# A change to a kernel

A Trainium2 kernel in raw Bass. Each change is traced through the code before it is run; then its result is given, and at the end why.

## The inputs

From the reference program:

~~~python
D_MODEL = 1024
BATCH = 1
SEQ = 128
DEPTH = 2
DEC_BATCH = 1
DEC_SEQ = 512
PAST_LEN = 128
GRID_W = 64
N_MIXERS = 2
N_DA = (DEPTH + 1) // 2
N_ML = DEPTH // 2
DA_HEADS = 8
DA_DK = 64
DA_DV = 2 * DA_DK
DA_QK = DA_HEADS * 2 * DA_DK
DA_V = DA_HEADS * DA_DV
ML_HEADS = 4
ML_DK = D_MODEL // 2 // ML_HEADS
ML_DV = D_MODEL // ML_HEADS
ML_QK = ML_HEADS * ML_DK
ML_V = ML_HEADS * ML_DV
ML_GATES = 2 * 2 * ML_HEADS
ML_IN = 2 * ML_QK + 2 * ML_V + ML_GATES
ML_CHUNK = 64
CONV_W = 3
D_FF = 2816
Q_BLOCK = 128
ROPE_THETA = 10000.0
ALPHA = (2 * DEPTH) ** 0.25
BETA = (8 * DEPTH) ** -0.25
EPS = 1e-5
kernel_name = 'hybrid_diffattn_mlstm_dit_step'
~~~

The reference program's inputs, by name, type and shape:

~~~text
x_prompt: float32 [1, 128, 1024]
x_sample: float32 [1, 512, 1024]
c: float32 [1, 1024]
cache_k: float32 [1, 1, 128, 8, 2, 64]
cache_v: float32 [1, 1, 128, 8, 128]
state_C: float32 [1, 1, 2, 4, 128, 256]
state_n: float32 [1, 1, 2, 4, 128]
state_m: float32 [1, 1, 2, 4]
c_ctx: float32 [1024]
ada_w: float32 [2, 1024, 6144]
ada_b: float32 [2, 6144]
ln_g: float32 [2, 2, 1024]
ln_b: float32 [2, 2, 1024]
da_w_qkv: float32 [1, 1024, 3072]
da_lam: float32 [1, 4, 64]
da_subln: float32 [1, 128]
da_w_o: float32 [1, 1024, 1024]
ml_w_in: float32 [1, 1024, 3088]
ml_conv_w: float32 [1, 3, 1024]
ml_conv_b: float32 [1, 1024]
ml_b_gate: float32 [1, 16]
ml_norm_w: float32 [1, 4, 256]
ml_w_out: float32 [1, 1024, 1024]
ffn_w_up: float32 [2, 1024, 5632]
ffn_conv_w: float32 [2, 3, 5632]
ffn_conv_b: float32 [2, 5632]
ffn_w_down: float32 [2, 2816, 1024]
~~~

## The kernel

This version passes the check below. Parts that the changes do not touch are left out, as marked.

~~~python
import math
from contextlib import ExitStack
import numpy as np
import concourse.bass as bass
from concourse import mybir
F32 = mybir.dt.float32
F32R = mybir.dt.float32r
ALU = mybir.AluOpType
ACT = mybir.ActivationFunctionType
AX = mybir.AxisListType
P = 128
D = 1024
KT = D // P
CTX, LAT = 128, 512
PAST = 128
C0, L0 = 1, CTX + 2
TP = 644
HALF = TP // 2
DFF = 2816
GH = DFF // P // 2
WMAX = GH * P
DA_HEADS, DK = 8, 64
ML_HEADS, MDK, MDV = 4, 128, 256
GRID_W = 64
DEPTH = 2
ALPHA = (2 * DEPTH) ** 0.25
EPS = 1e-5
LAM_INIT = 0.8 - 0.6 * math.exp(-0.3 * 0)
QSCALE = DK ** -0.5
KSCALE = MDK ** -0.5
NMOD = 6 * KT
AS = KT
NA = DEPTH * NMOD // AS
BUILD = 3
V_ADAB = 0
V_LNG = V_ADAB + DEPTH * NMOD
V_LNB = V_LNG + DEPTH * 2 * KT
V_FCW = V_LNB + DEPTH * 2 * KT
V_FCB = V_FCW + DEPTH * 2 * 3 * 2 * GH
V_MCW = V_FCB + DEPTH * 2 * 2 * GH
V_MCB = V_MCW + 3 * KT
V_SUB = V_MCB + KT
V_MNW = V_SUB + 1
V_N0 = V_MNW + KT
V_M0 = V_N0 + 2 * ML_HEADS
V_BG = V_M0 + 2 * ML_HEADS
V_LAM = V_BG + 16
V_COND = V_LAM + 4 * DK
NV = V_COND + 2 * KT
U_QKV = 0
U_WO = U_QKV + 3 * DA_HEADS
U_FFN0 = U_WO + KT
U_MLIN = U_FFN0 + 2 * (2 * GH + KT)
U_MLOUT = U_MLIN + 6 * ML_HEADS
U_FFN1 = U_MLOUT + KT
U_END = U_FFN1 + 2 * (2 * GH + KT)
MCOP = 3 * DA_HEADS + 4 * GH
PIECES = ((0, 0, L0 - 1, 0, 0), (0, L0 - 1, HALF, L0 - 1, 1), (1, 0, HALF, HALF, 1))
SPANS = ((C0, C0 + CTX, 0), (L0, L0 + LAT, 1))
def hybrid_step(nc, a, o):
    ctx = ExitStack()
    with ctx:
        def sb(name, shape, dt=F32, scope=ctx):
            return scope.enter_context(nc.sbuf_tensor(name, shape, dt))
        def ps(name, shape, scope=ctx):
            return scope.enter_context(nc.psum_tensor(name, shape, F32))
        def sem(name):
            return ctx.enter_context(nc.semaphore(name))
        X = sb("X", [P, KT, TP])
        Hh = sb("Hh", [P, KT, TP], F32R)
        Hl = sb("Hl", [P, KT, TP], F32R)
        wraw = [sb(f"wraw{k}", [P, WMAX]) for k in range(2)]
        whi = [sb(f"whi{k}", [P, WMAX], F32R) for k in range(2)]
        wlo = [sb(f"wlo{k}", [P, WMAX], F32R) for k in range(2)]
# ... lines 75 to 77 left out
        mean_w = sb("mean_w", [P, P])
        cond = sb("cond", [P, KT, 2])
        mods = sb("mods", [P, DEPTH * NMOD, 2])
        la = sb("la", [P, KT, 2])
        lb = sb("lb", [P, KT, 2])
        xa = sb("xa", [P, KT])
        xb = sb("xb", [P, KT])
        nst = sb("nst", [P, 2, ML_HEADS])
        mst = sb("mst", [P, 2, ML_HEADS])
        sx = sb("sx", [P, TP + 2])
        ss = sb("ss", [P, TP])
        rs = sb("rs", [P, 2, HALF])
        h32t = sb("h32t", [P, 2, TP])
        h32 = [h32t[:, k, :] for k in range(2)]
        with ExitStack() as s:
            sq = sb("sq", [P, KT, TP], F32, s)
        with ExitStack() as s:
            Gh = sb("Gh", [P, GH, TP], F32R, s)
            Gl = sb("Gl", [P, GH, TP], F32R, s)
            fus = [sb(f"fus{k}", [P, TP + 2], F32, s) for k in range(2)]
            fcv = [sb(f"fcv{k}", [P, TP], F32, s) for k in range(2)]
            fsg = sb("fsg", [P, TP], F32, s)
            fpr = sb("fpr", [P, TP], F32, s)
        with ExitStack() as s:
            awr = [sb(f"awr{k}", [P, 2, 512], F32, s) for k in range(AS)]
            ahi = [sb(f"ahi{k}", [P, 2, 512], F32R, s) for k in range(AS // 2)]
            alo = [sb(f"alo{k}", [P, 2, 512], F32R, s) for k in range(AS // 2)]
# ... lines 105 to 107 left out
        with ExitStack() as s:
# ... lines 109 to 112 left out
            KW = TP - 2 + PAST
# ... lines 114 to 145 left out
            c0 = sb("c0", [P, 2, MDV], F32, s)
# ... lines 147 to 158 left out
            gt = sb("gt", [P, 5, 16], F32, s)
# ... lines 160 to 168 left out
        pj = [ps(f"pj{k}", [P, 2, 512]) for k in range(1)]
        with ExitStack() as s:
            pj.append(ps("pj1", [P, 2, 512], s))
            st_mu = ps("st_mu", [P, 2, 512], s)
            st_va = ps("st_va", [P, 2, 512], s)
# ... lines 174 to 188 left out
        w_hi, w_lo = sem("w_hi"), sem("w_lo")
        tile_done = sem("tile_done")
        pj_copied = sem("pj_copied")
        pj_added = sem("pj_added")
# ... lines 193 to 197 left out
        cond_hi, cond_ready, ones_ready = sem("cond_hi"), sem("cond_ready"), sem("ones_ready")
        h32_ready, h_hi, h_ready = sem("h32_ready"), sem("h_hi"), sem("h_ready")
        o_ready, x_ready = sem("o_ready"), sem("x_ready")
        sx_ready, mu_done, d_ready, sq_ready, ss_ready, va_done, sd_ready = (
            sem(n) for n in ("sx_ready", "mu_done", "d_ready", "sq_ready", "ss_ready", "va_done", "sd_ready"))
        conv_ready, silu_ready, prod_ready, g_hi, g_ready = (
            sem(n) for n in ("conv_ready", "silu_ready", "prod_ready", "g_hi", "g_ready"))
        out_done, y_ready = sem("out_done"), sem("y_ready")
# ... lines 206 to 227 left out
        def loop(eng, n, body):
            with eng.Fori(0, n) as i:
                body(i)
# ... lines 231 to 243 left out
                def body(i):
                    for k in range(AS):
                        sp.wait_ge(aw_lo[k % 2], AS // 2 * i + k // 2 + 1)
                        sp.dma_start(awr[k][:, :, :].rearrange("p a n -> p (a n)"), w[bass.ds(AS * i + AS + k, 1)].rearrange(
                            "a p n -> p (a n)")).then_inc(aw_landed[k], 16)
                loop(sp, NA - 1, body)
            def load_run(w, base, n, width, at=0):
                def body(i):
                    for k in range(2):
                        load(w[bass.ds(2 * i + k + at, 1)].rearrange("a p n -> p (a n)"), base // 2 + i, k, width)
# ... lines 254 to 285 left out
        def _(pool):
            nc.gpsimd.memset(ones[:, :], 1.0)
            nc.gpsimd.memset(mean_w[:, :], 1.0 / D).then_inc(ones_ready, 1)
            def split_run(base, n, width):
                def body(i):
                    for k in range(2):
                        pool.wait_ge(w_hi, base + 2 * i + k + 1)
                        nc.gpsimd.tensor_tensor(wlo[k][:, 0:width], wraw[k][:, 0:width],
                                                whi[k][:, 0:width].bitcast(F32), ALU.subtract).then_inc(w_lo, 1)
                loop(pool, n // 2, body)
            def modulation(i):
                for k in range(0, AS, 2):
                    pool.wait_ge(aw_hi, AS * i + k + 1)
                    nc.gpsimd.tensor_tensor(alo[k % 4][:, :, :], awr[k][:, :, :], ahi[k % 4][:, :, :].bitcast(F32),
                                            ALU.subtract).then_inc(aw_lo[0], 1)
            loop(pool, NA, modulation)
            def split_ffn(base):
                for half in range(2):
                    b = base + half * (2 * GH + KT)
                    split_run(b + 2 * (1 - half), 2 * GH - 2 * (1 - half), D)
                    split_run(b + 2 * GH, KT, WMAX)
            def output_lo(src, h_inst):
                def body(j):
                    pool.wait_ge(h_hi, KT * h_inst + j + 1)
                    lo, x, hi = (t[:, bass.ds(j, 1), :].rearrange("p a t -> p (a t)") for t in (Hl, src, Hh))
                    nc.gpsimd.tensor_tensor(lo, x, hi.bitcast(F32), ALU.subtract).then_inc(o_ready, 1)
                loop(pool, KT, body)
            def residual(n):
                for j in range(KT):
                    pool.wait_ge(h32_ready, KT * (n + 1) + j + 1)
                    nc.gpsimd.tensor_scalar(X[:, j, :], X[:, j, :], xa[:, j:j + 1], xb[:, j:j + 1], ALU.mult,
                                            ALU.add).then_inc(x_ready, 1)
            split_run(U_QKV, 3 * DA_HEADS + 2, D)
            output_lo(O32, 1)
            split_run(U_WO + 2, KT, D)
            residual(0)
            split_ffn(U_FFN0)
            split_run(U_MLIN, 2, D)
            residual(1)
            split_run(U_MLIN + 2, 6 * ML_HEADS, D)
            output_lo(O32m, 4)
            split_run(U_MLOUT + 2, KT, D)
            residual(2)
            split_ffn(U_FFN1)
        @block.tensor
        def _(pe):
            mm = nc.tensor.matmul
            def tile(pair, k, ks, n_k=KT, src=None, pairs=1, read=None):
                v = 2 * pair + k
                hi, lo = src or (Hh, Hl)
                out = pj[k if pairs == 2 else 0]
                if ks[0] == 0:
                    pe.wait_ge(w_lo, v + 1)
                    if read is None and (not isinstance(v, int) or v > 0):
                        read = (pj_copied, v)
                    if read:
                        pe.wait_ge(*read)
                for j in ks:
                    wh, wl = whi[k][:, j * P:(j + 1) * P], wlo[k][:, j * P:(j + 1) * P]
                    for n, (w, x) in enumerate(((wh, hi), (wh, lo), (wl, hi))):
                        for c in range(2):
                            last = mm(out[:, c, 0:HALF], w, x[:, j, c * HALF:(c + 1) * HALF],
                                      start=(j == 0 and n == 0), stop=(j == n_k - 1 and n == 2))
                if ks[-1] == n_k - 1:
                    last.then_inc(tile_done, 1)
            FULL = range(KT)
            def first_pair(pair, n_k, ready, base, src=None, reads=((), ())):
                for j in range(n_k):
                    pe.wait_ge(ready, base + j + 1)
                    for k in range(2):
                        tile(pair, k, [j], n_k, src, pairs=2, read=reads[k])
# ... lines 357 to 368 left out
                def body(i):
                    for c in range(2):
                        n = 2 * i + c
                        if not isinstance(i, int) or i > 0:
                            pe.wait_ge(row_copied, n - 1)
                        for kp in range(KT // 2):
                            k = KT // 2 * c + kp
                            pe.wait_ge(aw_lo[k % 2], AS // 2 * i + k // 2 + 1)
                            for r in range(2):
                                for part, w in enumerate((ahi[k % 4], alo[k % 4])):
                                    last = mm(prow[c][:, :], condr[:, 2 * kp + r, :], w[:, r, :],
                                              start=(kp + r + part == 0), stop=(kp == KT // 2 - 1 and r + part == 2))
                            last.then_inc(aw_used, 1)
                        if not isinstance(i, int) or n > 0:
                            turn_rows(n - 1, 1 - c)
# ... lines 384 to 386 left out
                    body(i)
                turn_rows(2 * NA - 1, 1)
            def layer_norm_stats(n):
                pe.wait_ge(sx_ready, KT * (n + 1))
                if n:
                    pe.wait_ge(sd_ready, n)
                for c in range(2):
                    last = mm(st_mu[:, c, 0:HALF], mean_w[:, :], sx[:, c * HALF:(c + 1) * HALF], start=True, stop=True)
                last.then_inc(mu_done, 1)
                for c in range(2):
                    pe.wait_ge(ss_ready, 2 * n + c + 1)
                    mm(st_va[:, c, 0:HALF], mean_w[:, :], ss[:, c * HALF:(c + 1) * HALF],
                       start=True, stop=True).then_inc(va_done, 1)
            def ffn(layer, base, h_inst):
                for half in range(2):
                    b = base + half * (2 * GH + KT)
                    def up(i):
                        for k in range(2):
                            tile(b // 2 + i, k, FULL, pairs=2, read=(pj_copied, copied + 2 * i + k - 1))
                    copied, added = 3 * DA_HEADS + (2 * layer + half) * 2 * GH + layer * 6 * ML_HEADS, KT * (1 + 2 * layer + half + layer)
                    pe.wait_ge(pj_added, added + 2)
                    if half == 0:
                        first_pair(b // 2, KT, h_ready, KT * h_inst)
                    else:
                        up(0)
                    with pe.Fori(1, GH) as i:
                        up(i)
                    def down(i):
                        for k in range(2):
                            tile((b + 2 * GH) // 2 + i, k, range(GH), GH, (Gh, Gl), pairs=2, read=(pj_added, added + 2 * i + k + 1))
                    pe.wait_ge(pj_copied, copied + 2 * GH)
                    first_pair((b + 2 * GH) // 2, GH, g_ready, GH * (2 * layer + half), (Gh, Gl))
                    with pe.Fori(1, KT // 2) as i:
                        down(i)
            pe.wait_ge(ones_ready, 1)
# ... lines 422 to 486 left out
            def step(m, par, first=False, last=False):
                h = 2 * m + par
                u = 3 + 9 * h
                n = 2 * m + 1 if par == 0 else 2 * m + 2
                vq = 6 * m + 3 * (par + 1)
                pq = [unit(m, 3 * (par + 1) + c) for c in range(3)]
                lo, hi = range(0, 4), range(4, 8)
                pe.wait_ge(qk_ready, 2 * h + 2)
                scores(5 * h, h, par, 4)
                if not last:
                    tile(*pq[0], lo)
                turn(5 * h, u, 4)
                scores(5 * h + 1, h, par, 0)
                if not last:
                    tile(*pq[0], hi)
                turn(5 * h + 1, u + 1, 0)
                scores(5 * h + 2, h, par, 1)
                values_ctx(h, par)
                if not last:
                    tile(*pq[1], lo)
                turn(5 * h + 2, u + 2, 1)
                scores(5 * h + 3, h, par, 2)
                if not last:
                    swap(vq, u + 3, h32[0])
                    tile(*pq[1], hi)
                e = 0 if last else 1
                turn(5 * h + 3, u + 3 + e, 2)
                scores(5 * h + 4, h, par, 3)
                if not last:
                    tile(*pq[2], lo)
                turn(5 * h + 4, u + 4 + e, 3)
                if not last:
                    swap(vq + 1, u + 6, h32[1])
                values_lat(h, par, u + 4 + e)
                if not last:
                    tile(*pq[2], hi)
                rms(h, u + 5 + 2 * e)
                if not last:
                    turn_v(vq + 2, u + 8)
# ... lines 526 to 635 left out
            def m_head(h):
                def unit(c):
                    return ML0 + 3 * h + c // 2, c % 2
                def mt(c, ks=FULL):
                    tile(*unit(c), ks, read=(pj_copied, MCOP + 6 * h + c))
                u = 2 + 13 * h
                lo, hi = range(0, 4), range(4, 8)
                mt(0)
                rows(u, h, 0)
                mt(1)
                rows(u + 1, h, 1)
                mt(2)
                m_scores(h, 0, 4)
                mt(3)
                m_turn(u + 2, h, 0, 4)
                m_scores(h, 1, 0)
                m_turn_v(u + 3, 0, MCOP + 6 * h + 3)
                m_turn_v(u + 4, 1, MCOP + 6 * h + 4)
                mt(4, lo)
                m_turn(u + 5, h, 1, 0)
                m_scores(h, 2, 1)
                mt(4, hi)
                m_turn(u + 6, h, 2, 1)
                m_scores(h, 3, 2)
                m_values(h, 0, u + 4)
                m_turn_k(u + 7)
                m_values(h, 1, u + 6)
                mt(5, lo)
                m_turn(u + 8, h, 3, 2)
                m_scores(h, 4, 3)
                m_states(u + 9, h)
                mt(5, hi)
                m_turn(u + 10, h, 4, 3)
                m_values(h, 2, u + 10)
                m_sum(u + 11, hO, mo_free, 3 * h + 3)
                m_sum(u + 12, sq2, msq_ready, h + 1)
# ... lines 672 to 682 left out
        def _(act):
            fn = nc.scalar.activation
            def split(pair, k, width=D, guard=True):
                act.wait_ge(w_landed[k], 16 * (pair + 1))
                if guard:
                    act.wait_ge(tile_done, 2 * pair + k - 1)
                nc.scalar.copy(whi[k][:, 0:width], wraw[k][:, 0:width]).then_inc(w_hi, 1)
            def evac(pair, k, dst, pairs=1):
                act.wait_ge(tile_done, 2 * pair + k + 1)
                nc.scalar.copy(dst.rearrange("p (a b) -> p a b", a=2), pj[k if pairs == 2 else 0][:, :, 0:HALF]
                               ).then_inc(pj_copied, 1)
            def h_build(inst, n32):
                for j in range(KT):
                    act.wait_ge(h32_ready, KT * n32 + j + 1)
                    nc.scalar.copy(Hh[:, j, :], h32[j % 2][:, :]).then_inc(h_hi, 1)
            def layer_norm(n):
                for c in range(2):
                    act.wait_ge(d_ready, 2 * n + c + 1)
                    fn(sq[:, :, c * HALF:(c + 1) * HALF], X[:, :, c * HALF:(c + 1) * HALF], ACT.Square).then_inc(sq_ready, 1)
                act.wait_ge(va_done, 2 * n + 2)
                fn(rs[:, :, :], st_va[:, :, 0:HALF], ACT.Sqrt, bias=EPS).then_inc(sd_ready, 1)
            def out_tiles(base, width=D, last_width=D):
                def body(i):
                    for k in range(2):
                        split(base // 2 + i + 1, k, width)
                loop(act, KT // 2 - 1, body)
                if last_width:
                    for k in range(2):
                        split(base // 2 + KT // 2, k, last_width)
            def ffn(layer, base, last=False):
                for half in range(2):
                    b = base + half * (2 * GH + KT)
                    cnt = (2 * layer + half) * GH
                    def body(i, width=D):
                        if not isinstance(i, int) or cnt + i > 0:
                            act.wait_ge(conv_ready, 2 * cnt + 2 * i)
                        evac(b // 2 + i, 0, fus[0][:, 1:TP + 1], pairs=2)
                        split(b // 2 + i + 1, 0, width)
                        evac(b // 2 + i, 1, fus[1][:, 1:TP + 1], pairs=2)
                        split(b // 2 + i + 1, 1, width)
                        act.wait_ge(conv_ready, 2 * cnt + 2 * i + 1)
                        fn(fsg[:, :], fcv[0][:, :], ACT.Silu).then_inc(silu_ready, 1)
                        act.wait_ge(prod_ready, cnt + i + 1)
                        g = Gh[:, bass.ds(i, 1), :].rearrange("p a t -> p (a t)") if not isinstance(i, int) else Gh[:, i, :]
                        nc.scalar.copy(g, fpr[:, :]).then_inc(g_hi, 1)
                    body(0)
                    with act.Fori(1, GH - 1) as i:
                        body(i)
                    body(GH - 1, WMAX)
                    b += 2 * GH
                    out_tiles(b, WMAX, 0 if last and half else D)
            act.wait_ge(vec_in, 16)
            fn(cond[:, :, :].rearrange("p a b -> p (a b)"), vec[:, V_COND:V_COND + 2 * KT], ACT.Silu)
            act.drain()
            nc.scalar.copy(condr[:, :, 0:2], cond[:, :, :]).then_inc(cond_hi, 1)
            def modulation(i, build=False):
                for k in range(AS):
                    act.wait_ge(aw_landed[k], 16 * (i + 1))
# ... lines 741 to 802 left out
            def output_hi(src, done, tiles, per=1):
                for j in tiles:
                    act.wait_ge(done, j // per + 1)
                    nc.scalar.copy(Hh[:, j, :], src[:, j, :]).then_inc(h_hi, 1)
# ... lines 807 to 879 left out
            step(DA_HEADS // 2 - 1, 0)
            step(DA_HEADS // 2 - 1, 1, last=True)
            output_hi(O32, onorm, (KT - 1,))
            out_tiles(U_WO)
            layer_norm(0)
            h_build(2, 1)
            ffn(0, U_FFN0, last=False)
            layer_norm(1)
            h_build(3, 2)
            act.wait_ge(wg_in, 16)
            nc.scalar.copy(wgh[:, :, :], wgf[:, :, :]).then_inc(wgh_ready, 1)
            act.wait_ge(ax_ready, 1)
            fn(lft[:, :], lft[:, :], ACT.Exp, scale=-1.0)
            act.drain()
            fn(lft[:, :], lft[:, :], ACT.Ln, bias=1.0).then_inc(ln_ready, 1)
            def m_exps(n, i):
                act.wait_ge(mm_ready, n + 1)
# ... lines 897 to 912 left out
            def m_head(h):
# ... lines 914 to 982 left out
                act.wait_ge(mt_free, u + 12)
                fn(sq2[:, :, :], hO[:, :, :], ACT.Square).then_inc(msq_ready, 1)
                act.wait_ge(mt_full, u + 13)
                fn(rs[:, :, :], mT[:, :, 0:HALF], ACT.Sqrt, scale=1.0 / MDV, bias=EPS).then_inc(mt_free, 1)
            m_head(0)
            with act.Fori(1, ML_HEADS) as h:
                m_head(h)
            split(U_MLOUT // 2, 1)
            output_hi(O32m, mout_done, range(KT), per=2)
            out_tiles(U_MLOUT)
            layer_norm(2)
            h_build(5, 3)
            ffn(1, U_FFN1, last=True)
            layer_norm(3)
        @block.vector
        def _(dve):
            tt, ts, stt = nc.vector.tensor_tensor, nc.vector.tensor_scalar, nc.vector.scalar_tensor_tensor
            def col(i, n=1):
                return vec[:, bass.ds(i, n)] if not isinstance(i, int) else vec[:, i:i + n]
            def add_bias(pm, t0, t1):
                b = vec[:, V_ADAB + t0:V_ADAB + t1]
                tt(mods[:, t0:t1, :], pm[:, t0:t1, :], b[:, :, None].to_broadcast([P, t1 - t0, 2]), ALU.add)
# ... lines 1005 to 1032 left out
            def mod(layer, which):
                at = layer * NMOD + which * KT
                return mods[:, at:at + KT, :]
            def coefficients(ln, shift=None, scale=None):
                at = (2 * ln[0] + ln[1]) * KT
                g, b = vec[:, V_LNG + at:V_LNG + at + KT], vec[:, V_LNB + at:V_LNB + at + KT]
                if shift is None:
                    ts(xa[:, :], g, 1.0, None, ALU.mult)
                    ts(xb[:, :], b, 1.0, None, ALU.mult)
                    dve.drain()
                    return
                ts(xa[:, :], g, ALPHA, None, ALU.mult)
                ts(xb[:, :], b, ALPHA, None, ALU.mult)
                ts(la[:, :, :], scale, 1.0, None, ALU.add)
                dve.drain()
                tt(lb[:, :, :], la[:, :, :], b[:, :, None].to_broadcast([P, KT, 2]), ALU.mult)
                dve.drain()
                tt(lb[:, :, :], lb[:, :, :], shift, ALU.add)
                tt(la[:, :, :], la[:, :, :], g[:, :, None].to_broadcast([P, KT, 2]), ALU.mult)
                dve.drain()
            def clear_pads(t):
                nc.vector.memset(t[:, 0:C0], 0.0)
                nc.vector.memset(t[:, C0 + CTX:L0], 0.0)
                nc.vector.memset(t[:, L0 + LAT:TP], 0.0)
            def h_build(inst):
                for k in range(2):
                    clear_pads(h32[k])
                dve.drain()
                def lo(j):
                    dve.wait_ge(h_hi, KT * inst + j + 1)
                    tt(Hl[:, j, :], h32[j % 2][:, :], Hh[:, j, :].bitcast(F32), ALU.subtract).then_inc(h_ready, 1)
                for j in range(KT):
                    if j >= 2:
                        lo(j - 2)
                    dve.drain()
                    for t0, t1, m in SPANS:
                        last = ts(h32[j % 2][:, t0:t1], X[:, j, t0:t1], la[:, j, m:m + 1], lb[:, j, m:m + 1],
                                  ALU.mult, ALU.add)
                    last.then_inc(h32_ready, 1)
                lo(KT - 2)
                lo(KT - 1)
            def gated(base, gate, pairs_of, acc, n):
                if acc:
                    nc.vector.memset(sx[:, :], 0.0)
                    dve.drain()
                def body(i):
                    for k in range(2):
                        dve.wait_ge(tile_done, base + 2 * i + k + 1)
                        for bank, c0, c1, at, m in PIECES:
                            x = X[:, bass.ds(2 * i + k, 1), at:at + c1 - c0].rearrange("p a t -> p (a t)")
                            gt = mods[:, bass.ds(gate + 2 * i + k, 1), m]
                            last = stt(out=x, in0=pj[k][:, bank, c0:c1], scalar=gt, in1=x, op0=ALU.mult, op1=ALU.add)
                        last.then_inc(pj_added, 1)
                        dve.drain()
                        if acc:
                            tt(sx[:, 0:TP], sx[:, 0:TP], X[:, bass.ds(2 * i + k, 1), :].rearrange("p a t -> p (a t)"),
                               ALU.add).then_inc(sx_ready, 1)
                            dve.drain()
                loop(dve, KT // 2, body)
            def layer_norm(n):
                dve.wait_ge(mu_done, n + 1)
                for c in range(2):
                    x = X[:, :, c * HALF:(c + 1) * HALF]
                    tt(x, x, st_mu[:, c:c + 1, 0:HALF].to_broadcast([P, KT, HALF]), ALU.subtract).then_inc(d_ready, 1)
                for c in range(2):
                    dve.wait_ge(sq_ready, 2 * n + c + 1)
                    nc.vector.tensor_reduce(ss[:, c * HALF:(c + 1) * HALF], sq[:, :, c * HALF:(c + 1) * HALF].rearrange(
                        "p j t -> p t j"), AX.X, ALU.add).then_inc(ss_ready, 1)
                dve.wait_ge(sd_ready, n + 1)
                nc.vector.reciprocal(rs[:, :, :], rs[:, :, :])
                dve.drain()
                for c in range(2):
                    x = X[:, :, c * HALF:(c + 1) * HALF]
                    tt(x, x, rs[:, c:c + 1, :].to_broadcast([P, KT, HALF]), ALU.mult)
                dve.drain()
            def ffn(layer, base):
                for k in range(2):
                    nc.vector.memset(fus[k][:, 0:1], 0.0)
                    nc.vector.memset(fus[k][:, TP + 1:TP + 2], 0.0)
                dve.drain()
                for half in range(2):
                    b = base + half * (2 * GH + KT)
                    cnt = (2 * layer + half) * GH
                    w0 = V_FCW + (2 * layer + half) * 3 * 2 * GH
                    b0 = V_FCB + (2 * layer + half) * 2 * GH
                    copied = 3 * DA_HEADS + layer * 6 * ML_HEADS + 2 * cnt
                    def body(i):
                        for k in range(2):
                            f, c = fus[k], fcv[k]
                            dve.wait_ge(pj_copied, copied + 2 * i + k + 1)
                            tap = [col(w0 + 2 * GH * t + 2 * i + k) for t in range(3)]
                            ts(c[:, :], f[:, 1:TP + 1], tap[1], col(b0 + 2 * i + k), ALU.mult, ALU.add)
                            dve.drain()
                            stt(out=c[:, :], in0=f[:, 0:TP], scalar=tap[0], in1=c[:, :], op0=ALU.mult, op1=ALU.add)
                            dve.drain()
                            stt(out=c[:, :], in0=f[:, 2:TP + 2], scalar=tap[2], in1=c[:, :], op0=ALU.mult,
                                op1=ALU.add).then_inc(conv_ready, 1)
                        dve.drain()
                        dve.wait_ge(silu_ready, cnt + i + 1)
                        tt(fpr[:, :], fsg[:, :], fcv[1][:, :], ALU.mult).then_inc(prod_ready, 1)
                        dve.drain()
                        dve.wait_ge(g_hi, cnt + i + 1)
                        gh, gl = (g[:, bass.ds(i, 1), :].rearrange("p a t -> p (a t)") for g in (Gh, Gl))
                        tt(gl, fpr[:, :], gh.bitcast(F32), ALU.subtract).then_inc(g_ready, 1)
                    loop(dve, GH, body)
                    if half == 0:
                        dve.wait_ge(x_ready, KT * (2 * layer + 1))
                    gated(b + 2 * GH, layer * NMOD + 5 * KT, 2, half == 1, None)
            nc.vector.memset(xa[:, :], 0.0).then_inc(pj_added, 1)
            nc.vector.memset(xb[:, :], 0.0).then_inc(pj_added, 1)
            dve.wait_ge(const_in, 16)
            tt(pick[:, :], ident[:, 0:2], ident[:, 2:4], ALU.add)
# ... lines 1145 to 1219 left out
            def step(m, par, last=False):
                h = 2 * m + par
                u = 3 + 9 * h
                n = h + 1
                e = 0 if last else 1
                for i, k in ((4, 0), (0, 1), (1, 2)):
                    nmax(5 * h + k, i)
                    combine(5 * h + k, i)
                    turned(5 * h + k, i)
                nmax(5 * h + 3, 2)
                if not last:
                    rotate(u + 3, h32[0])
                combine(5 * h + 3, 2)
                if not last:
                    q_lo(n, 1 - par)
                turned(5 * h + 3, 2)
                nmax(5 * h + 4, 3)
                combine(5 * h + 4, 3)
                turned(5 * h + 4, 3)
                if not last:
                    rotate(u + 6, h32[1])
                    k_lo(n, 1 - par)
                dve.wait_ge(t_free, u + 6 + 2 * e)
                nc.vector.reciprocal(rs[:, :, :], rs[:, :, :])
                dve.drain()
                ot = O32[:, bass.ds(h, 1), :].rearrange("p a t -> p (a t)") if not isinstance(h, int) else O32[:, h, :]
                stt(out=ot, in0=ot, scalar=lam[:, 6:7], in1=rs[:, :, :].rearrange("p a b -> p (a b)"), op0=ALU.mult,
                    op1=ALU.mult).then_inc(onorm, 1)
                if not last:
                    values_lo(n, 1 - par)
# ... lines 1250 to 1260 left out
            step(DA_HEADS // 2 - 1, 0)
            step(DA_HEADS // 2 - 1, 1, last=True)
            coefficients((0, 0), mod(0, 3), mod(0, 4))
            gated(U_WO, 2 * KT, 2, True, 0)
            for w in range(2):
                dve.wait_ge(kv_out[w], 16 * DA_HEADS)
            layer_norm(0)
            h_build(2)
            ffn(0, U_FFN0)
            layer_norm(1)
            coefficients((0, 1), mod(1, 0), mod(1, 1))
            h_build(3)
            nc.vector.memset(vc[:, MDV:MDV + 2], 1.0)
            nc.vector.memset(msm[:, 22:24], 0.0)
            nc.vector.memset(mask[:, 0:3 * P], 0.0)
# ... lines 1276 to 1462 left out
                m_head(h)
            dve.wait_ge(x_ready, 2 * KT)
            coefficients((1, 0), mod(1, 3), mod(1, 4))
            gated(U_MLOUT, NMOD + 2 * KT, 2, True, 0)
            layer_norm(2)
            dve.wait_ge(c_out, 32 * ML_HEADS)
            h_build(5)
            ffn(1, U_FFN1)
            coefficients((1, 1))
            layer_norm(3)
            for j in range(KT):
                ts(X[:, j, :], X[:, j, :], xa[:, j:j + 1], xb[:, j:j + 1], ALU.mult, ALU.add).then_inc(y_ready, 1)
def _rope_tables():
    nf = DK // 4
    inv = (np.float32(10000.0) ** (-np.arange(nf, dtype=np.float32) / np.float32(nf))).astype(np.float32)
    tok = np.arange(LAT)
    pos = np.stack([tok // GRID_W, tok % GRID_W]).astype(np.float32)
    t = np.zeros((P, 2, LAT), np.float32)
    for p in range(P):
        d = p % DK
        ang = pos[d // (2 * nf)] * inv[d % nf]
        t[p, 0] = np.cos(ang)
        t[p, 1] = np.sin(ang) * (-1.0 if d % (2 * nf) < nf else 1.0)
    return t
# ... lines 1487 to 1496 left out
def _units(w, tiles, kt):
    return np.ascontiguousarray(w.reshape(kt, P, -1, P).transpose(2, 1, 0, 3)[tiles].reshape(len(tiles), P, kt * P))
# ... lines 1499 to 1535 left out
_OUTS = {"yT": (P, KT, TP), "cache_kT": (DA_HEADS, P, CTX), "cache_vT": (DA_HEADS, P, CTX),
         "state_C": (2 * ML_HEADS, P, MDV), "state_n": (P, 2 * ML_HEADS), "state_m": (2 * ML_HEADS,)}
def kernel(**inputs):
# ... lines 1539 to 1542 left out
    a = {n[3:]: nc.dram_tensor(n, v.shape, F32, kind="ExternalInput").ap() for n, v in arrays.items()}
    o = {n: nc.dram_tensor(f"out_{n}", s, F32, kind="ExternalOutput").ap() for n, s in _OUTS.items()}
# ... lines 1545 to 1553 left out
~~~

## The check

Each version is built for the chip and then run in the instruction-level simulator with its race detector on. The run must end, and the outputs must be finite and agree with the reference within bounds. A version can fail by a data race, a semaphore race, a deadlock, NaN or inf, wrong values, a read of memory that it has not written, or a refusal by the build. The simulator fills memory that was never written with NaN and refuses most reads of bytes that still belong to an earlier tile.

## Change 1, to the kernel above

~~~diff
--- before.py
+++ after.py
@@ -55,6 +55,8 @@
 U_FFN1 = U_MLOUT + KT
 U_END = U_FFN1 + 2 * (2 * GH + KT)
 MCOP = 3 * DA_HEADS + 4 * GH
+RUNS = (0, 2, 3, 5)
+LAST = KT - 1
 PIECES = ((0, 0, L0 - 1, 0, 0), (0, L0 - 1, HALF, L0 - 1, 1), (1, 0, HALF, HALF, 1))
 SPANS = ((C0, C0 + CTX, 0), (L0, L0 + LAT, 1))
 def hybrid_step(nc, a, o):
@@ -90,14 +92,13 @@
         h32t = sb("h32t", [P, 2, TP])
         h32 = [h32t[:, k, :] for k in range(2)]
         with ExitStack() as s:
-            sq = sb("sq", [P, KT, TP], F32, s)
-        with ExitStack() as s:
             Gh = sb("Gh", [P, GH, TP], F32R, s)
             Gl = sb("Gl", [P, GH, TP], F32R, s)
             fus = [sb(f"fus{k}", [P, TP + 2], F32, s) for k in range(2)]
             fcv = [sb(f"fcv{k}", [P, TP], F32, s) for k in range(2)]
             fsg = sb("fsg", [P, TP], F32, s)
             fpr = sb("fpr", [P, TP], F32, s)
+            sqj = [sb(f"sqj{k}", [P, TP], F32, s) for k in range(2)]
         with ExitStack() as s:
             awr = [sb(f"awr{k}", [P, 2, 512], F32, s) for k in range(AS)]
             ahi = [sb(f"ahi{k}", [P, 2, 512], F32R, s) for k in range(AS // 2)]
@@ -198,8 +199,9 @@
         cond_hi, cond_ready, ones_ready = sem("cond_hi"), sem("cond_ready"), sem("ones_ready")
         h32_ready, h_hi, h_ready = sem("h32_ready"), sem("h_hi"), sem("h_ready")
         o_ready, x_ready = sem("o_ready"), sem("x_ready")
-        sx_ready, mu_done, d_ready, sq_ready, ss_ready, va_done, sd_ready = (
-            sem(n) for n in ("sx_ready", "mu_done", "d_ready", "sq_ready", "ss_ready", "va_done", "sd_ready"))
+        sx_ready, mu_done, musq_ready, sq_ready, ss_ready, va_done, var_ready, rstd_ready, rstd_psum, xn_ready = (
+            sem(n) for n in ("sx_ready", "mu_done", "musq_ready", "sq_ready", "ss_ready", "va_done", "var_ready", "rstd_ready",
+                             "rstd_psum", "xn_ready"))
         conv_ready, silu_ready, prod_ready, g_hi, g_ready = (
             sem(n) for n in ("conv_ready", "silu_ready", "prod_ready", "g_hi", "g_ready"))
         out_done, y_ready = sem("out_done"), sem("y_ready")
@@ -299,34 +301,61 @@
                     nc.gpsimd.tensor_tensor(alo[k % 4][:, :, :], awr[k][:, :, :], ahi[k % 4][:, :, :].bitcast(F32),
                                             ALU.subtract).then_inc(aw_lo[0], 1)
             loop(pool, NA, modulation)
-            def split_ffn(base):
-                for half in range(2):
-                    b = base + half * (2 * GH + KT)
-                    split_run(b + 2 * (1 - half), 2 * GH - 2 * (1 - half), D)
-                    split_run(b + 2 * GH, KT, WMAX)
+            def split_ffn(base, n, first):
+                b = base + 2 * GH + KT
+                split_run(base + first, 2 * GH - first, D)
+                split_run(base + 2 * GH, KT, WMAX)
+                split_run(b, 2 * GH, D)
+                out_split(b + 2 * GH, n, WMAX, 0)
             def output_lo(src, h_inst):
                 def body(j):
                     pool.wait_ge(h_hi, KT * h_inst + j + 1)
                     lo, x, hi = (t[:, bass.ds(j, 1), :].rearrange("p a t -> p (a t)") for t in (Hl, src, Hh))
                     nc.gpsimd.tensor_tensor(lo, x, hi.bitcast(F32), ALU.subtract).then_inc(o_ready, 1)
                 loop(pool, KT, body)
-            def residual(n):
+            def out_split(base, n, width, first):
+                for i in range(first, KT):
+                    k = i % 2
+                    pool.wait_ge(w_hi, base + i + 1)
+                    nc.gpsimd.tensor_tensor(wlo[k][:, 0:width], wraw[k][:, 0:width],
+                                            whi[k][:, 0:width].bitcast(F32), ALU.subtract).then_inc(w_lo, 1)
+                    if i == first:
+                        if n:
+                            pool.wait_ge(va_done, n)
+                        nc.gpsimd.memset(ss[:, :], 0.0)
+                    j = i - 2
+                    if j >= 0:
+                        add_square(n, j)
+                for j in range(KT - 2, LAST):
+                    add_square(n, j)
+            def add_square(n, j):
+                pool.wait_ge(sq_ready, KT * n + j + 1)
+                nc.gpsimd.tensor_tensor(ss[:, :], ss[:, :], sqj[j % 2][:, :], ALU.add).then_inc(ss_ready, 1)
+            def h_lo(inst):
                 for j in range(KT):
-                    pool.wait_ge(h32_ready, KT * (n + 1) + j + 1)
+                    pool.wait_ge(h_hi, KT * inst + j + 1)
+                    nc.gpsimd.tensor_tensor(Hl[:, j, :], h32[j % 2][:, :], Hh[:, j, :].bitcast(F32), ALU.subtract).then_inc(h_ready, 1)
+            def residual():
+                for j in range(KT):
                     nc.gpsimd.tensor_scalar(X[:, j, :], X[:, j, :], xa[:, j:j + 1], xb[:, j:j + 1], ALU.mult,
                                             ALU.add).then_inc(x_ready, 1)
             split_run(U_QKV, 3 * DA_HEADS + 2, D)
             output_lo(O32, 1)
-            split_run(U_WO + 2, KT, D)
-            residual(0)
-            split_ffn(U_FFN0)
+            out_split(U_WO, 0, D, 2)
+            split_run(U_FFN0, 2, D)
+            h_lo(2)
+            residual()
+            split_ffn(U_FFN0, 1, 2)
             split_run(U_MLIN, 2, D)
-            residual(1)
+            h_lo(3)
+            residual()
             split_run(U_MLIN + 2, 6 * ML_HEADS, D)
             output_lo(O32m, 4)
-            split_run(U_MLOUT + 2, KT, D)
-            residual(2)
-            split_ffn(U_FFN1)
+            out_split(U_MLOUT, 2, D, 2)
+            split_run(U_FFN1, 2, D)
+            h_lo(5)
+            residual()
+            split_ffn(U_FFN1, 3, 2)
         @block.tensor
         def _(pe):
             mm = nc.tensor.matmul
@@ -387,16 +416,22 @@
                     body(i)
                 turn_rows(2 * NA - 1, 1)
             def layer_norm_stats(n):
-                pe.wait_ge(sx_ready, KT * (n + 1))
+                pe.wait_ge(sx_ready, LAST * (n + 1))
                 if n:
-                    pe.wait_ge(sd_ready, n)
+                    pe.wait_ge(rstd_psum, n)
                 for c in range(2):
-                    last = mm(st_mu[:, c, 0:HALF], mean_w[:, :], sx[:, c * HALF:(c + 1) * HALF], start=True, stop=True)
+                    mm(st_mu[:, c, 0:HALF], mean_w[:, :], sx[:, c * HALF:(c + 1) * HALF], start=True, stop=False)
+                pe.wait_ge(ss_ready, LAST * (n + 1))
+                for c in range(2):
+                    mm(st_va[:, c, 0:HALF], mean_w[:, :], ss[:, c * HALF:(c + 1) * HALF], start=True, stop=False)
+                pe.wait_ge(pj_added, 2 + KT * (RUNS[n] + 1))
+                for c in range(2):
+                    last = mm(st_mu[:, c, 0:HALF], mean_w[:, :], X[:, LAST, c * HALF:(c + 1) * HALF], start=False, stop=True)
                 last.then_inc(mu_done, 1)
+                pe.wait_ge(sq_ready, KT * (n + 1))
                 for c in range(2):
-                    pe.wait_ge(ss_ready, 2 * n + c + 1)
-                    mm(st_va[:, c, 0:HALF], mean_w[:, :], ss[:, c * HALF:(c + 1) * HALF],
-                       start=True, stop=True).then_inc(va_done, 1)
+                    last = mm(st_va[:, c, 0:HALF], mean_w[:, :], sqj[LAST % 2][:, c * HALF:(c + 1) * HALF], start=False, stop=True)
+                last.then_inc(va_done, 1)
             def ffn(layer, base, h_inst):
                 for half in range(2):
                     b = base + half * (2 * GH + KT)
@@ -414,8 +449,12 @@
                     def down(i):
                         for k in range(2):
                             tile((b + 2 * GH) // 2 + i, k, range(GH), GH, (Gh, Gl), pairs=2, read=(pj_added, added + 2 * i + k + 1))
-                    pe.wait_ge(pj_copied, copied + 2 * GH)
-                    first_pair((b + 2 * GH) // 2, GH, g_ready, GH * (2 * layer + half), (Gh, Gl))
+                    d = (b + 2 * GH) // 2
+                    for js in (range(GH - 1), (GH - 1,)):
+                        for k in range(2):
+                            for j in js:
+                                pe.wait_ge(g_ready, GH * (2 * layer + half) + j + 1)
+                                tile(d, k, [j], GH, (Gh, Gl), pairs=2, read=(pj_copied, copied + 2 * GH - 1 + k))
                     with pe.Fori(1, KT // 2) as i:
                         down(i)
             pe.wait_ge(ones_ready, 1)
@@ -691,16 +730,38 @@
                 act.wait_ge(tile_done, 2 * pair + k + 1)
                 nc.scalar.copy(dst.rearrange("p (a b) -> p a b", a=2), pj[k if pairs == 2 else 0][:, :, 0:HALF]
                                ).then_inc(pj_copied, 1)
-            def h_build(inst, n32):
+            def h_build(inst, n):
                 for j in range(KT):
-                    act.wait_ge(h32_ready, KT * n32 + j + 1)
-                    nc.scalar.copy(Hh[:, j, :], h32[j % 2][:, :]).then_inc(h_hi, 1)
+                    act.wait_ge(xn_ready, KT * n + j + 1)
+                    if j >= 2:
+                        act.wait_ge(h_ready, KT * (n + 1) + j - 1)
+                    for t0, t1, m in SPANS:
+                        fn(h32[j % 2][:, t0:t1], X[:, j, t0:t1], ACT.Identity, scale=la[:, j, m:m + 1], bias=lb[:, j, m:m + 1])
+                    for t0, t1, m in SPANS:
+                        last = fn(Hh[:, j, t0:t1], X[:, j, t0:t1], ACT.Identity, scale=la[:, j, m:m + 1], bias=lb[:, j, m:m + 1])
+                    last.then_inc(h_hi, 1)
+            def square(n, j):
+                act.wait_ge(pj_added, 2 + KT * RUNS[n] + j + 1)
+                if j >= 2:
+                    act.wait_ge(ss_ready, LAST * n + j - 1)
+                fn(sqj[j % 2][:, :], X[:, j, :], ACT.Square).then_inc(sq_ready, 1)
             def layer_norm(n):
-                for c in range(2):
-                    act.wait_ge(d_ready, 2 * n + c + 1)
-                    fn(sq[:, :, c * HALF:(c + 1) * HALF], X[:, :, c * HALF:(c + 1) * HALF], ACT.Square).then_inc(sq_ready, 1)
-                act.wait_ge(va_done, 2 * n + 2)
-                fn(rs[:, :, :], st_va[:, :, 0:HALF], ACT.Sqrt, bias=EPS).then_inc(sd_ready, 1)
+                nc.scalar.preload_act_table_set("natural_log_exp_and_others")
+                act.wait_ge(mu_done, n + 1)
+                fn(rs[:, :, :], st_mu[:, :, 0:HALF], ACT.Square).then_inc(musq_ready, 1)
+                act.wait_ge(var_ready, n + 1)
+                fn(rs[:, :, :].rearrange("p a b -> p (a b)"), sx[:, 0:TP], ACT.Ln)
+                act.drain()
+                fn(rs[:, :, :], rs[:, :, :], ACT.Exp, scale=-0.5).then_inc(rstd_ready, 1)
+                act.drain()
+                nc.scalar.copy(st_va[:, :, 0:HALF], rs[:, :, :]).then_inc(rstd_psum, 1)
+            def acc_tiles(base, n, width, last_width):
+                for j in range(KT):
+                    if j < KT - 2:
+                        split(base // 2 + j // 2 + 1, j % 2, width)
+                    elif last_width:
+                        split(base // 2 + KT // 2, j % 2, last_width)
+                    square(n, j)
             def out_tiles(base, width=D, last_width=D):
                 def body(i):
                     for k in range(2):
@@ -730,7 +791,10 @@
                         body(i)
                     body(GH - 1, WMAX)
                     b += 2 * GH
-                    out_tiles(b, WMAX, 0 if last and half else D)
+                    if half:
+                        acc_tiles(b, 2 * layer + 1, WMAX, 0 if last else D)
+                    else:
+                        out_tiles(b, WMAX)
             act.wait_ge(vec_in, 16)
             fn(cond[:, :, :].rearrange("p a b -> p (a b)"), vec[:, V_COND:V_COND + 2 * KT], ACT.Silu)
             act.drain()
@@ -880,12 +944,12 @@
             step(DA_HEADS // 2 - 1, 0)
             step(DA_HEADS // 2 - 1, 1, last=True)
             output_hi(O32, onorm, (KT - 1,))
-            out_tiles(U_WO)
+            acc_tiles(U_WO, 0, D, D)
             layer_norm(0)
-            h_build(2, 1)
+            h_build(2, 0)
             ffn(0, U_FFN0, last=False)
             layer_norm(1)
-            h_build(3, 2)
+            h_build(3, 1)
             act.wait_ge(wg_in, 16)
             nc.scalar.copy(wgh[:, :, :], wgf[:, :, :]).then_inc(wgh_ready, 1)
             act.wait_ge(ax_ready, 1)
@@ -989,11 +1053,14 @@
                 m_head(h)
             split(U_MLOUT // 2, 1)
             output_hi(O32m, mout_done, range(KT), per=2)
-            out_tiles(U_MLOUT)
+            acc_tiles(U_MLOUT, 2, D, D)
             layer_norm(2)
-            h_build(5, 3)
+            h_build(5, 2)
             ffn(1, U_FFN1, last=True)
             layer_norm(3)
+            for j in range(KT):
+                act.wait_ge(xn_ready, KT * 3 + j + 1)
+                fn(X[:, j, :], X[:, j, :], ACT.Identity, scale=xa[:, j:j + 1], bias=xb[:, j:j + 1]).then_inc(y_ready, 1)
         @block.vector
         def _(dve):
             tt, ts, stt = nc.vector.tensor_tensor, nc.vector.tensor_scalar, nc.vector.scalar_tensor_tensor
@@ -1054,57 +1121,47 @@
                 nc.vector.memset(t[:, 0:C0], 0.0)
                 nc.vector.memset(t[:, C0 + CTX:L0], 0.0)
                 nc.vector.memset(t[:, L0 + LAT:TP], 0.0)
-            def h_build(inst):
-                for k in range(2):
-                    clear_pads(h32[k])
-                dve.drain()
-                def lo(j):
-                    dve.wait_ge(h_hi, KT * inst + j + 1)
-                    tt(Hl[:, j, :], h32[j % 2][:, :], Hh[:, j, :].bitcast(F32), ALU.subtract).then_inc(h_ready, 1)
-                for j in range(KT):
-                    if j >= 2:
-                        lo(j - 2)
-                    dve.drain()
-                    for t0, t1, m in SPANS:
-                        last = ts(h32[j % 2][:, t0:t1], X[:, j, t0:t1], la[:, j, m:m + 1], lb[:, j, m:m + 1],
-                                  ALU.mult, ALU.add)
-                    last.then_inc(h32_ready, 1)
-                lo(KT - 2)
-                lo(KT - 1)
-            def gated(base, gate, pairs_of, acc, n):
+            def gated(base, gate, acc):
                 if acc:
                     nc.vector.memset(sx[:, :], 0.0)
+                    for k in range(2):
+                        clear_pads(h32[k])
                     dve.drain()
-                def body(i):
-                    for k in range(2):
-                        dve.wait_ge(tile_done, base + 2 * i + k + 1)
-                        for bank, c0, c1, at, m in PIECES:
-                            x = X[:, bass.ds(2 * i + k, 1), at:at + c1 - c0].rearrange("p a t -> p (a t)")
-                            gt = mods[:, bass.ds(gate + 2 * i + k, 1), m]
-                            last = stt(out=x, in0=pj[k][:, bank, c0:c1], scalar=gt, in1=x, op0=ALU.mult, op1=ALU.add)
-                        last.then_inc(pj_added, 1)
+                def tile(j, k):
+                    dve.wait_ge(tile_done, base + j + 1)
+                    for bank, c0, c1, at, m in PIECES:
+                        x = X[:, bass.ds(j, 1), at:at + c1 - c0].rearrange("p a t -> p (a t)")
+                        gt = mods[:, bass.ds(gate + j, 1), m]
+                        last = stt(out=x, in0=pj[k][:, bank, c0:c1], scalar=gt, in1=x, op0=ALU.mult, op1=ALU.add)
+                    last.then_inc(pj_added, 1)
+                if not acc:
+                    def body(i):
+                        for k in range(2):
+                            tile(2 * i + k, k)
                         dve.drain()
-                        if acc:
-                            tt(sx[:, 0:TP], sx[:, 0:TP], X[:, bass.ds(2 * i + k, 1), :].rearrange("p a t -> p (a t)"),
-                               ALU.add).then_inc(sx_ready, 1)
-                            dve.drain()
-                loop(dve, KT // 2, body)
+                    loop(dve, KT // 2, body)
+                    return
+                for j in range(KT):
+                    tile(j, j % 2)
+                    if j < LAST:
+                        dve.drain()
+                        tt(sx[:, 0:TP], sx[:, 0:TP], X[:, j, :], ALU.add).then_inc(sx_ready, 1)
+                        dve.drain()
             def layer_norm(n):
-                dve.wait_ge(mu_done, n + 1)
-                for c in range(2):
-                    x = X[:, :, c * HALF:(c + 1) * HALF]
-                    tt(x, x, st_mu[:, c:c + 1, 0:HALF].to_broadcast([P, KT, HALF]), ALU.subtract).then_inc(d_ready, 1)
-                for c in range(2):
-                    dve.wait_ge(sq_ready, 2 * n + c + 1)
-                    nc.vector.tensor_reduce(ss[:, c * HALF:(c + 1) * HALF], sq[:, :, c * HALF:(c + 1) * HALF].rearrange(
-                        "p j t -> p t j"), AX.X, ALU.add).then_inc(ss_ready, 1)
-                dve.wait_ge(sd_ready, n + 1)
-                nc.vector.reciprocal(rs[:, :, :], rs[:, :, :])
-                dve.drain()
-                for c in range(2):
-                    x = X[:, :, c * HALF:(c + 1) * HALF]
-                    tt(x, x, rs[:, c:c + 1, :].to_broadcast([P, KT, HALF]), ALU.mult)
-                dve.drain()
+                dve.wait_ge(va_done, n + 1)
+                dve.wait_ge(musq_ready, n + 1)
+                sx2 = sx[:, 0:TP].rearrange("p (a b) -> p a b", a=2)
+                stt(out=sx2, in0=rs[:, :, :], scalar=-1.0, in1=st_va[:, :, 0:HALF], op0=ALU.mult, op1=ALU.add)
+                dve.drain()
+                ts(sx[:, 0:TP], sx[:, 0:TP], 0.0, EPS, ALU.max, ALU.add).then_inc(var_ready, 1)
+                dve.wait_ge(rstd_ready, n + 1)
+                tt(st_mu[:, :, 0:HALF], st_mu[:, :, 0:HALF], rs[:, :, :], ALU.mult)
+                dve.wait_ge(rstd_psum, n + 1)
+                for j in range(KT):
+                    x = X[:, j, :].rearrange("p (a b) -> p a b", a=2)
+                    tt(x, x, st_va[:, :, 0:HALF], ALU.mult)
+                    dve.drain()
+                    tt(x, x, st_mu[:, :, 0:HALF], ALU.subtract).then_inc(xn_ready, 1)
             def ffn(layer, base):
                 for k in range(2):
                     nc.vector.memset(fus[k][:, 0:1], 0.0)
@@ -1137,7 +1194,12 @@
                     loop(dve, GH, body)
                     if half == 0:
                         dve.wait_ge(x_ready, KT * (2 * layer + 1))
-                    gated(b + 2 * GH, layer * NMOD + 5 * KT, 2, half == 1, None)
+                    if half:
+                        if layer == 0:
+                            coefficients((0, 1), mod(1, 0), mod(1, 1))
+                        else:
+                            coefficients((1, 1))
+                    gated(b + 2 * GH, layer * NMOD + 5 * KT, half == 1)
             nc.vector.memset(xa[:, :], 0.0).then_inc(pj_added, 1)
             nc.vector.memset(xb[:, :], 0.0).then_inc(pj_added, 1)
             dve.wait_ge(const_in, 16)
@@ -1261,15 +1323,12 @@
             step(DA_HEADS // 2 - 1, 0)
             step(DA_HEADS // 2 - 1, 1, last=True)
             coefficients((0, 0), mod(0, 3), mod(0, 4))
-            gated(U_WO, 2 * KT, 2, True, 0)
+            gated(U_WO, 2 * KT, True)
             for w in range(2):
                 dve.wait_ge(kv_out[w], 16 * DA_HEADS)
             layer_norm(0)
-            h_build(2)
             ffn(0, U_FFN0)
             layer_norm(1)
-            coefficients((0, 1), mod(1, 0), mod(1, 1))
-            h_build(3)
             nc.vector.memset(vc[:, MDV:MDV + 2], 1.0)
             nc.vector.memset(msm[:, 22:24], 0.0)
             nc.vector.memset(mask[:, 0:3 * P], 0.0)
@@ -1463,15 +1522,11 @@
                 m_head(h)
             dve.wait_ge(x_ready, 2 * KT)
             coefficients((1, 0), mod(1, 3), mod(1, 4))
-            gated(U_MLOUT, NMOD + 2 * KT, 2, True, 0)
+            gated(U_MLOUT, NMOD + 2 * KT, True)
             layer_norm(2)
             dve.wait_ge(c_out, 32 * ML_HEADS)
-            h_build(5)
             ffn(1, U_FFN1)
-            coefficients((1, 1))
             layer_norm(3)
-            for j in range(KT):
-                ts(X[:, j, :], X[:, j, :], xa[:, j:j + 1], xb[:, j:j + 1], ALU.mult, ALU.add).then_inc(y_ready, 1)
 def _rope_tables():
     nf = DK // 4
     inv = (np.float32(10000.0) ** (-np.arange(nf, dtype=np.float32) / np.float32(nf))).astype(np.float32)
~~~

### Trace

1. Hunks in order.
- Constants: `RUNS`, `LAST` = 7.
- SBUF: `sq` goes. `sqj` (2 x [128, 644]) ends the FFN scope.
- Semaphores: `d_ready`, `sd_ready` go. `musq_ready`, `var_ready`, `rstd_ready`, `rstd_psum`, `xn_ready` come.
- Pool: `out_split`, `add_square` and `h_lo` added; `residual` loses its wait.
- PE: statistics open on seven tiles and close on tile 7. The first down pair is reordered.
- ACT: builds `h32` and `Hh`, squares tiles, computes rstd with Ln and Exp, writes y.
- DVE: `h_build` goes. `gated` unrolls when `acc`. `layer_norm` is rewritten and `coefficients` moves into `ffn`.

2. Space. From the FFN scope's start, roughly: `Gh` 28336, `Gl` to 56672, `fus` to 61840, `fcv` to 66992, `fsg` to 69568, `fpr` to 72144, `sqj` to 77296. Growth is roughly 5152 bytes. `awr`, `ahi` and `alo` alone take 65536 in a sibling scope. Printed persistent buffers come to roughly 110 KiB, so the FFN path stays near 190 KiB against about 208.

3. Do the Pool splits keep their units? Before: `split_run(U_WO + 2, KT, D)` did WO units 2..7 and FFN0 units 0, 1. After: `out_split(U_WO, 0, D, 2)` does 2..7 and `split_run(U_FFN0, 2, D)` does two. `split_ffn(..., first=2)` starts at 2, with 20 units in half 0, 8 down, 22 in half 1, 8 down. U_WO = 24, U_FFN0 = 32, U_MLIN = 92, U_MLOUT = 116 are all even, so `i % 2` picks the same slot. Counts agree.

4. Can ACT and Pool block each other in `acc_tiles`? For n = 0, ACT j = 0 splits WO unit 2, then squares after `pj_added` >= 3. Pool i = 2 waits for that unit's `w_hi`, clears `ss`, adds square 0 on `sq_ready` >= 1. ACT j = 2 splits unit 4, then waits `ss_ready` >= 1, already due. Middle: j = 5 splits unit 7 and needs `ss_ready` >= 4; Pool i = 6 supplied add 4, the fifth. Last: j = 7 needs >= 6, adds 0..5; Pool i = 7 gives add 5. Pool then adds 6 and stops with 7 = LAST. With `first=0` the same holds, and n = 3 skips the next split on both sides. No cycle.

5. Is `sqj` overwritten while read? Square 7 writes slot 1 after add 5; square 6 writes slot 0 after add 4. Across norms, `var_ready` follows `va_done`, which follows PE's waits on `ss_ready` >= 7(n+1) and `sq_ready` >= 8(n+1). Every slot is free by then. `ss` is cleared after `va_done` >= n.

6. Is `ss` safe within Pool? `memset`, then `tensor_tensor` adds into it, with no completion wait. The Trainium skill (GPSIMD Engine Reference) says a wait is needed where an instruction reads partitions that a different core wrote; core k keeps its own sixteen here. The read and write use the same partitions, so that hazard is not met.

7. PE statistics. `st_mu[:, c]` and `st_va[:, c]` are four separate 2 KiB banks. Each bank gets one `start=True` and one `start=False`, so no group clears another's bits. Tile 7 of X needs `2 + KT * (RUNS[n] + 1)`: n = 0 gives 10, n = 1 gives 26, n = 2 gives 34, n = 3 gives 50. Runs WO, FFN0 a, FFN0 b, MLOUT, FFN1 a, FFN1 b make indices 0, 2, 3, 5 correct. `sx_ready` rises by seven per norm.

8. Norm handshake. ACT squares `st_mu` into `rs` while PE may write `st_va`: different banks. DVE waits `va_done` and `musq_ready`, forms variance in `sx` (PE has finished reading it), drains, clamps, adds EPS. ACT does Ln, drain, Exp with -0.5: rstd. DVE rescales `st_mu` while ACT writes `st_va`, again different banks. DVE waits `rstd_psum`, multiplies X by rstd, drains, subtracts mean times rstd. Each DVE operation has at most one PSUM tensor input, and PSUM writes are fp32. Does the first subtraction see the rescaled `st_mu`? A multiply and a `dve.drain()` stand between. Clamping keeps Ln's input at least EPS.

9. ACT `h_build`. `xn_ready` >= 8n + j + 1 orders X. For n = 0, j = 2 it waits `h_ready` >= 9, the first low part of instance 2 given eight from instance 0; j = 7 waits 14. Pool's `h_lo` waits `h_hi` and supplies them in sequence. `la` and `lb` were written before `gated`.

10. `Hh` pads are now not written; `h32` pads are cleared in `gated`. Pool forms `Hl` = 0 - `Hh` there. The products give wh·hi - wh·hi + wl·hi, so zero old pads remain zero and finite nonzero ones leave only the small low-weight product. The pads' values come from `O32` and `O32m`, whose initialisation is left out.

11. Early clearing of `h32`, and `coefficients` moved. Could Pool or ACT still read `h32`, `xa` or `la`? In `ffn` half 0 DVE waits `x_ready` >= 8 or 24; residual follows `h_lo`, which follows every ACT read. Before MLOUT the wait is 16. Those three sites close. Residual itself starts after the final `h_hi`, so ACT's X reads are complete.

12. First down pair. k = 0 waits `pj_copied` >= copied + 21, evacuation of up tile 20; k = 1 waits copied + 22. Ten `g_ready` steps for slot 0, then slot 1, then j = 10 for both. ACT's splits of both units precede its last Silu and need only up tiles, and Pool follows in order. Neither accumulation shares a bank.

13. Integer `bass.ds(j, 1)` in `gated` keeps the three-dimensional view before rearrange. The final ACT loop waits `xn_ready` 25..32 before rewriting each X tile, and `xa`, `xb` come from `coefficients((1, 1))`. Ln and Exp share the preloaded set, as the Trainium skill (ScalarE: Activation LUTs) lists.

14. Overlay timing. ACT writes `sqj` at roughly offset 72144 before DVE's `kv_out` wait, and before `c_out` for n = 2. Formerly `sq` sat at offset 0 and followed `kv_out` in norm 0. Whether a buffer in an outgoing DMA lies at roughly 72144..77296 is left out. `gates` and its PSUM place are also left out, so DVE's longer use of `st_mu` against it cannot be tested.

15. Weighing: counts, slots and banks close on the printed lines. The riskiest new access is the `sqj` write during the WO run; PE and Pool readers are closed by `pj_added`, which follows the whole `O32` low-part pass, while DMA readers stay unseen. If anything fails, a race there is likeliest. The forecast is a pass.

Verdict before the run: it passes the check (chance of passing: 64 in 100).

### Result

The version failed with a data race.

~~~text
RaceCondition: Single-core race (core 0)
READ(ss) without proper synchronization with prior op WRITE(ss) which is Pool instruction #102, but this READ is only synchronized with Pool instructions through #100.
Prior Instruction I-620 :  PL Memset out=[dt.float32@ss_set:[[644, 128], [1, 644]]] mode=Const constant=0 
Current Instruction I-622 :  PL TensorTensor wait:S[sq_ready]>=1 out=[dt.float32@ss_set:[[644, 128], [1, 644]]] in=[dt.float32@ss_set:[[644, 128], [1, 644]], dt.float32@sqj0_set:[[644, 128], [1, 644]]] op=AluOpType.add  update:S[ss_ready]++1
~~~

## Trying a fix

Pool instruction #102 is the Memset of `ss` (I-620). The TensorTensor I-622, `add_square(0, 0)`, reads `ss` but waits only for `sq_ready` >= 1, and its known Pool progress ends at #100. Issue order is not completion, so matching partitions, on which step 6 relied, do not close it. The change set this off by moving the sum to Pool: `memset(ss...)` signals nothing. The same slip recurs in adds 1 to 6 of every norm, each reading the previous add's output; `ss_ready` counts those adds, but Pool never waits for it. A repair can give the first add a completion count for the memset and each later add `ss_ready` >= 7n + j. Waiting in `add_square` covers both call places; a separate semaphore leaves the sevens in `ss_ready` intact.

~~~diff
--- before.py
+++ after.py
@@ -206,4 +206,5 @@
             sem(n) for n in ("conv_ready", "silu_ready", "prod_ready", "g_hi", "g_ready"))
         out_done, y_ready = sem("out_done"), sem("y_ready")
+        ss_zero = sem("ss_zero")
         lam_prod, lam_exp = sem("lam_prod"), sem("lam_exp")
         sc_done, nmax_ready, exp_ready, att_ready = (sem(n) for n in ("sc_done", "nmax_ready", "exp_ready", "att_ready"))
@@ -323,5 +324,5 @@
                         if n:
                             pool.wait_ge(va_done, n)
-                        nc.gpsimd.memset(ss[:, :], 0.0)
+                        nc.gpsimd.memset(ss[:, :], 0.0).then_inc(ss_zero, 1)
                     j = i - 2
                     if j >= 0:
@@ -330,4 +331,8 @@
                     add_square(n, j)
             def add_square(n, j):
+                if j:
+                    pool.wait_ge(ss_ready, LAST * n + j)
+                else:
+                    pool.wait_ge(ss_zero, n + 1)
                 pool.wait_ge(sq_ready, KT * n + j + 1)
                 nc.gpsimd.tensor_tensor(ss[:, :], ss[:, :], sqj[j % 2][:, :], ALU.add).then_inc(ss_ready, 1)
~~~

The memset raises `ss_zero` to n + 1 before add 0, and add j waits for exactly the 7n + j adds before it, so every read of `ss` follows its writer. Both waits name earlier Pool instructions and cannot form a cycle. The patch takes one more semaphore and no SBUF; the left-out total likely leaves room for it. The larger risk is a later fault that the stop hid, such as `sqj` over left-out buffers or the new norm handshake. Chance of passing: 66 in 100.

The patched version failed with a data race.

~~~text
RaceCondition: Single-core race (core 0)
WRITE(fus1) without proper synchronization with prior op READ(c0) that updates c_out to 112, but this WRITE only waited on c_out >= 96. The prior op is SDMA packets on HWDGE queue of Activation (qActDynamicHW) engines 0,1,2,3,4,5,6,7,8,9,10,11,12,13,14,15 (#42 on engine 0).
Prior Instruction I-8557 : ACT DMACopy out=[dt.float32@out_state_C_set:R[Activation_tmp_8555][[256, 128], [1, 256]], R64[Activation_bcreg1_lo:Activation_bcreg1_hi]] in=[dt.float32@c0_set:[[512, 128], [1, 256]], R64[Activation_bcreg1_lo:Activation_bcreg1_hi]] queue=qActDynamicHW mode=Copy oob_is_err=True cce_op=AluOpType.bypass single_packet=False ant_dge_precooked=True  update:S[c_out]+=16
[cut]
~~~

### A second try, on top of the first

The `ss` race is gone: the message now names a fault which it hid. I-8557, an ACT-issued DMA, reads `c0` and raises `c_out` to 112; the WRITE of `fus1` has only `c_out` >= 96 behind it. The writer's line is cut; it is likely ACT's `evac` into `fus[1]` in `ffn(1, ...)`, overlaid on `c0`. DVE waits for 32 * 4 = 128, but after `layer_norm(2)`. Before the change ACT's `h_build` followed DVE's `h32_ready`, raised after that wait. Change 1 made ACT wait for `xn_ready`, raised inside `layer_norm(2)`, so the 128 no longer reaches ACT. A repair can put it before those signals. Moving DVE's wait ahead of the norm does this for ACT and, through `h_hi`, Pool, as `kv_out` already does in norm 0.

~~~diff
--- before.py
+++ after.py
@@ -1529,6 +1529,6 @@
             coefficients((1, 0), mod(1, 3), mod(1, 4))
             gated(U_MLOUT, NMOD + 2 * KT, True)
+            dve.wait_ge(c_out, 32 * ML_HEADS)
             layer_norm(2)
-            dve.wait_ge(c_out, 32 * ML_HEADS)
             ffn(1, U_FFN1)
             layer_norm(3)
~~~

Every `xn_ready` of norm 2 now follows all eight state transfers, and ACT's writes of `fus` and `Gh` follow those signals. The count 128 is unchanged, and the transfers were issued in `m_head`, before ACT reaches the norm, so no cycle arises. Norms 0 and 1 have likely run already. What remains untested is the second FFN with its sums, the last norm and the final values. Chance of passing: 77 in 100.

The patched version passed the check.

The run confirms both orderings together: no race remained, and the outputs stayed in bounds. The move of the `c_out` wait was not tested alone, and the patched version was not run on a chip. Both patches cure by real waits on completion. Given up is norm 2's overlap with the state transfers; the Pool sum stays. That `evac` is the writer of `fus1` is inferred, since the message's line for the writer is cut. That `m_head` issues the transfers rests on left-out lines.

## Why change 1 failed

First rule, from the first message: program order on Pool does not count for a read of Pool's own output. A wait on the other operand's producer reaches back too little: ACT releases square j on `ss_ready` >= 7n + j - 1, which covers adds only through j - 2. Before the change DVE's `tensor_reduce` wrote `ss` and signalled PE, and Pool never read it.

Second rule: a wait on one engine protects another only through a signal raised after it. `h32_ready` was such a signal for ACT; the change replaced it with one raised earlier.

Harm of the `ss` fault on a chip is unclear. The Trainium skill (GPSIMD Engine Reference) describes stale reads where a different core wrote the partitions. Both operands here have 128 partitions and the same start, so each core reads its own share. The unordered `c_out` case differs: a DMA's source may be overwritten before it is read.

The trace in hindsight. Step 6 went wrong. It quoted the pair, "`memset`, then `tensor_tensor` adds into it, with no completion wait", and closed it because each core keeps its own sixteen partitions. A hazard named for different cores was taken as proof that the same-core case needs no wait. The printed code showed a memset without `then_inc`.

Step 4 miscounts: `ss_ready` >= 4 needs adds 0 to 3, and add 3 comes at Pool i = 5, not add 4 at i = 6. Its no-cycle finding stands.

Step 14 looked at the right semaphore but only at `sqj`. In the patched version ACT still writes `sqj` for n = 2 without first waiting for `c_out` >= 128, and the check passed. The second race was on `fus1`. Steps 9 and 11 checked the new ACT `h_build` for its own operands and did not ask what the old `h32_ready` had also carried to ACT, DVE's `c_out` wait.

To carry over. When a change puts an accumulator on Pool, check that every read of the accumulator waits on a semaphore that covers the immediately preceding Pool write, the clearing memset included; for Pool's own reads an explicit drain between the two serves too. When it replaces a signal between engines, list each earlier wait, DMA completions included, that the old signal carried and the receiver still needs. Check that the new signal is raised after it, or that another wait of the receiver covers it.
